# A change to a kernel

A Trainium2 kernel in raw Bass. Each change is traced through the code before it is run; then its result is given, and at the end why.

## The inputs

From the reference program:

~~~python
D_MODEL = 1024
BATCH = 1
SEQ = 256
DEPTH = 2
N_MIXERS = 2
N_A_LAYERS = (DEPTH + N_MIXERS - 1) // N_MIXERS
N_B_LAYERS = DEPTH // N_MIXERS
HG_HEADS = 8
HG_DK = D_MODEL // HG_HEADS
HG_DV = D_MODEL // HG_HEADS
HG_CHUNK = 128
LRU_WIDTH = D_MODEL
LRU_BLOCKS = 4
LRU_BW = LRU_WIDTH // LRU_BLOCKS
CONV_W = 4
CONV_LEFT = 2
LRU_C = 8.0
PEER_HEADS = 8
PEER_NKEYS = 128
PEER_NEXPERTS = PEER_NKEYS * PEER_NKEYS
PEER_DQ = 256
PEER_TOPK = 16
PEER_BLOCK = 128
EPS = 1e-6
DEEPNORM_ALPHA = (2 * DEPTH) ** 0.25
DEEPNORM_BETA = (8 * DEPTH) ** -0.25
LN_EPS = 1e-5
RMS_EPS = 1e-6
NUM_BUCKETS = 32
REL_MAX_DIST = 2048
REL_HEADS = 4
GDN_HEADS = 6
GDN_DK = 128
GDN_DV = 128
GDN_CONV = 4
GDN_CHUNK = 64
GDN_QK = GDN_HEADS * GDN_DK
GDN_V = GDN_HEADS * GDN_DV
SWA_CONFIGS = ((128, 1), (512, 4), (2048, 16))
SWA_GROUPS = len(SWA_CONFIGS)
SWA_HEADS = 4
SWA_HEAD_DIM = 64
SWA_BLOCK = 128
SWA_QKV = SWA_GROUPS * SWA_HEADS * SWA_HEAD_DIM
SWA_OUT = SWA_HEADS * SWA_HEAD_DIM
def setup_inputs(seed=0):
    out = dict(first_inputs(seed))
    for name, value in second_inputs(seed + 1).items():
        if name != "x":
            out[name + "_2"] = value
    return out
def setup_inputs(seed=0):
    import zlib
    import numpy as np
    out = dict(_drawn_inputs(seed))
    spreads = {}
    factors = {'norm_g': 2.822,
     'hg_norm_g': 7.714,
     'lru_b_a': 8.0,
     'lru_b_x': 8.0,
     'rel_bias_2': 5.798,
     'gdn_norm_w_2': 5.396,
     'diff_lambda_2': 8.0,
     'diff_norm_w_2': 7.075,
     'gla_b_gate_2': 7.167,
     'gla_norm_w_2': 7.266,
     'ffn_conv_b_2': 6.584}
    for name, (base, spread) in spreads.items():
        noise = np.random.default_rng([zlib.crc32(name.encode()), seed]).standard_normal(out[name].shape)
        drawn = base * np.exp(spread * noise) if base else spread * noise
        out[name] = jnp.asarray(drawn.astype(out[name].dtype))
    for name, factor in factors.items():
        out[name] = (out[name] * factor).astype(out[name].dtype)
    return out
~~~

## The kernel

This version passes the check below. Parts that the changes do not touch are left out, as marked.

~~~python
import math
from contextlib import ExitStack
import numpy as np
import concourse.bass as bass
from concourse import mybir
F32 = mybir.dt.float32
U32 = mybir.dt.uint32
ALU = mybir.AluOpType
ACT = mybir.ActivationFunctionType
AX = mybir.AxisListType
P = 128
T = 256
TT = T // P
D = 1024
DC = D // P
RING = 8
TILE = 1024
HG_HEADS = 8
LRU_BLOCKS = 4
PEER_HEADS = 8
NKEYS = 128
TOPK = 16
GDN_HEADS = 6
SWA_GROUPS, SWA_HEADS, SWA_DH = 3, 4, 64
SWA_CONFIGS = ((128, 1), (512, 4), (2048, 16))
DIFF_HEADS = 4
GLA_HEADS, GLA_DK = 4, 64
GLA_TAU = 16.0
GATE_RANK = 16
D_FF = 2816
FC = D_FF // P
NUM_BUCKETS, REL_MAX = 32, 2048
LRU_C = 8.0
DEPTH = 2
ALPHA = (2 * DEPTH) ** 0.25
LAM_INIT = 0.8 - 0.6 * math.exp(-0.3)
PAIR_LEVELS = 7
DIAGONAL, CROSS = PAIR_LEVELS, PAIR_LEVELS + 1
SKEW = 512
NEG = -1e30
PARAMS = [
# ... lines 42 to 48 left out
CONSTS = [
    ("ident", P), ("ones", P), ("mean_d", P), ("mean_head", P), ("iota", NKEYS), ("iota16", TOPK),
    ("tri", P), ("strict", P), ("pairs", PAIR_LEVELS * P), ("eps", 2), ("zero", P),
]
SMALL = [("w_ba", DC * 2 * GDN_HEADS), ("w_gd", DC * GATE_RANK), ("w_gate", 2 * P)]
def columns(table):
    at, out = 0, {}
    for name, n in table:
        out[name] = (at, n)
        at += n
    return out, at
STREAM = [
    ("hg_in", 5 * DC), ("hg_out", DC), ("wq0", 2 * PEER_HEADS), ("keys0", 2),
    ("experts0", 2 * NKEYS),
    ("lru_in", 2 * DC), ("lru_gates", 8), ("lru_out", DC),
    ("wq1", 2 * PEER_HEADS), ("keys1", 2), ("experts1", 2 * NKEYS),
    ("even_in", 42), ("even_out", DC), ("up0", 2 * FC), ("down0", FC),
    ("odd_in", 24), ("odd_out", DC), ("up1", 2 * FC), ("down1", FC),
]
STREAM_AT, STREAM_USED = columns(STREAM)
STREAM_TILES = -(-STREAM_USED // RING) * RING
class Tally:
    def __init__(self):
        self.count = {}
    def up(self, sem, by=1):
        self.count[id(sem)] = self.count.get(id(sem), 0) + by
        return self.count[id(sem)]
    def value(self, sem):
        return self.count.get(id(sem), 0)
def wide(ap, *shape):
    return ap.broadcast_to(list(shape))
def over(ap, n):
    return wide(ap.unsqueeze(1), ap.shape[0], n, ap.shape[1])
def build(nc, tiles, ada_in, x_in, params_in, consts_in, small_in, masks_in, lam_in, bias_in, skew, out, stop=99):
# ... lines 83 to 86 left out
    with ctx:
        def sb(name, cols, dt=F32):
            return ctx.enter_context(nc.sbuf_tensor(name, [P, cols], dt))
        sems = {}
        def sem(name):
            if name not in sems:
                sems[name] = ctx.enter_context(nc.semaphore(name))
            return sems[name]
        X = sb("X", DC * T)
        H = sb("H", DC * T)
        ring = sb("ring", RING * TILE)
        BIG = sb("BIG", 128 * T)
        par = sb("par", n_params)
# ... lines 100 to 105 left out
        act_v = sb("act_v", 4 * T)
        inv = sb("inv", T)
        SM = sb("SM", n_small)
        stat = sb("stat", 16)
        PA = ctx.enter_context(nc.psum_tensor("PA", [P, 4 * 512], F32))
        PB = ctx.enter_context(nc.psum_tensor("PB", [P, 4 * 512], F32))
        def p(name, i=0, n=None):
            at, size = pcol[name]
            return par[:, at + i:at + i + (size if n is None else n)]
        def c(name, i=0, n=None):
            at, size = ccol[name]
            return con[:, at + i:at + i + (size if n is None else n)]
        def big(at, n):
            return BIG[:, at:at + n]
        def chunks(ap, t=T):
            return ap.rearrange("p (c t) -> p c t", t=t)
        ident = c("ident")
        TMP = big(120 * T, DC * T)
        loaded = [sem(f"tile_loaded_{i}") for i in range(RING)]
        tile_done = sem("tile_done")
        ada_loaded = [sem(f"ada_loaded_{i}") for i in range(DC)]
        taken = sem("product_taken")
        PRODUCTS = [("hg_in", 5 * DC), ("hg_out", DC), ("wq0", 16), ("lru_in", 16), ("lru_out", DC),
# ... lines 129 to 131 left out
        def product_slot(i):
            return PB[:, (i % 4) * 512:(i % 4) * 512 + T]
        HG = []
# ... lines 135 to 141 left out
        ADA_RING, ADA_SUMS = big(40 * T, DC * TILE), big(72 * T, 12 * D)
        HG_G = big(32 * T, DC * T)
        HG_MIX = big(108 * T, DC * T)
        LRU = dict(xc=big(0, 8 * T), y=big(8 * T, 8 * T),
# ... lines 146 to 148 left out
        EVEN = dict(q=big(0, 6 * T), k=big(6 * T, 6 * T), v=big(12 * T, 6 * T), z=big(18 * T, 6 * T),
# ... lines 150 to 154 left out
                    c=big(105 * T, 6 * T), ct=big(111 * T, 6 * T), p1=big(42 * T, 6 * T),
                    p2=big(117 * T, 6 * T), d0=big(105 * T, 3 * T), r1=big(108 * T, 3 * T),
                    d1=big(111 * T, 3 * T), ba=big(123 * T, 24), g=big(123 * T + 24, 12),
                    beta=big(123 * T + 36, 12), nbeta=big(123 * T + 48, 12),
# ... lines 159 to 162 left out
        ODD = dict(qc=big(0, 4 * T), kc=big(4 * T, 4 * T), vc=big(8 * T, 4 * T), r=big(20 * T, 4 * T),
# ... lines 164 to 167 left out
        GLA = dict(chunks=2, heads=GLA_HEADS, v_made=False, q=big(12 * T, 2 * T), k=big(14 * T, 2 * T),
                   v=big(16 * T, 4 * T), b=big(24 * T, 2 * T), e=big(26 * T, 2 * T),
                   kh=big(28 * T, 2 * T), qh=big(30 * T, 2 * T), at=big(32 * T, 4 * T),
                   ax=big(36 * T, 2 * T), vt=big(38 * T, 4 * T))
        REL, ONEHOT, ROWS = big(0, 512), big(512, SKEW), big(1024, 4 * SKEW)
        MASK_LOW, MASK_SWA, MASK_CAUSAL, MASK_BUCKET = 0, 7 * P, 7 * P + 6 * T, 7 * P + 8 * T
        KEY_SCORES = [big((16 + 8 * t) * T, 8 * T) for t in range(TT)]
        SPARE, CAND, CAND_SPARE, PICK = (big((32 + 8 * i) * T, 8 * T) for i in range(4))
        VAL, IDX, IDX_F = (big((64 + i) * T, T) for i in range(3))
        CVAL, CPOS, HIGH, LOW, HIGH_F, LOW_F, GATE = (big(67 * T + i * P, P) for i in range(7))
        GSUM = big(71 * T, PEER_HEADS)
        def chosen(t, j):
            return big(72 * T + (t * 3 + j) * P, P)
        block = ctx.enter_context(nc.Block())
        @block.sync
        def _(sp):
            w = Tally()
            sp.dma_start(par[:, :], params_in).then_inc(sem("params_loaded"), 16)
            sp.dma_start(X[:, :], x_in).then_inc(sem("x_loaded"), 16)
            sp.dma_start(con[:, :], consts_in).then_inc(sem("consts_loaded"), 16)
            sp.dma_start(SM[:, :], small_in).then_inc(sem("small_loaded"), 16)
            def load(s, n):
                sp.dma_start(ring[:, s * TILE:(s + 1) * TILE], tiles[n]).then_inc(loaded[s], 16)
            for s in range(RING):
                load(s, s)
            ends = {1: "hg_out", 2: "experts0", 3: "lru_out", 4: "experts1", 5: "even_out", 6: "down0"}
            used = sum(STREAM_AT[ends[stop]]) if stop in ends else STREAM_USED
            with sp.Fori(1, -(-used // RING)) as it:
                for s in range(RING):
                    sp.wait_ge(tile_done, it * RING + (s - RING + 1))
                    load(s, it * RING + s)
            sp.wait_ge(sem("result_ready"), w.up(sem("result_ready")))
            sp.dma_start(out, X[:, :]).then_inc(sem("result_stored"), 16)
            sp.wait_ge(sem("result_stored"), w.up(sem("result_stored"), 16))
        @block.tensor
        def _(pe):
            w = Tally()
            mm = nc.tensor.matmul
            def tile(n, it=0):
                pe.wait_ge(loaded[n % RING], (it + (n // RING + 1)) * 16)
                return ring[:, (n % RING) * TILE:(n % RING + 1) * TILE]
            def loop(n, body, peel=0):
                full = n // RING
                if full < 2 + (peel > 0):
                    for i in range(n):
                        body(i, 0)
                    return
                for i in range(RING * peel):
                    body(i, 0)
                with pe.Fori(peel, full) as it:
                    for i in range(RING):
                        body(i, it)
                for i in range(RING * full, n):
                    body(i, 0)
            def linear(name, src):
                r0, n = STREAM_AT[name]
                q0 = product_at[name][0]
                def body(i, it):
                    wt = tile(r0 + i, it)
                    if not isinstance(it, int) or q0 + i >= 4:
                        pe.wait_ge(taken, it * RING + (q0 + i - 3))
                    for k in range(DC):
                        ins = mm(product_slot(q0 + i), wt[:, k * P:(k + 1) * P],
                                 src[:, k * T:(k + 1) * T], start=k == 0, stop=k == DC - 1)
                    ins.then_inc(tile_done, 1)
                loop(n, body, peel=1 if q0 == 0 else 0)
            def all_taken(name):
                q0, n = product_at[name]
                pe.wait_ge(taken, q0 + n)
            def ada(first, last):
                pe.wait_ge(sem("ada_sums_ready"), last)
                for m in range(first * DC, last * DC):
                    ins = mm(PA[:, m:m + 1], ADA_SUMS[:, m * P:(m + 1) * P], c("ones", 0, 1),
                             start=True, stop=True)
                ins.then_inc(sem("ada_psum"), 1)
            def column_sums(squares, mat, dst):
                for k in range(DC):
                    ins = mm(dst, mat, squares[:, k * T:(k + 1) * T], start=k == 0, stop=k == DC - 1)
                return ins
            def rms():
                pe.wait_ge(sem("squares_ready"), w.up(sem("squares_ready")))
                column_sums(TMP, c("mean_d"), PA[:, 0:T]).then_inc(sem("mean_square_ready"), 1)
            def layer_norm():
                pe.wait_ge(sem("x_ready"), w.up(sem("x_ready")))
                column_sums(X[:, :], c("mean_d"), PA[:, 0:T]).then_inc(sem("mean_ready"), 1)
                rms()
            def head_sums(n, src, mat, dst):
                for h in range(n):
                    ins = mm(dst[:, h * T:(h + 1) * T], mat, src[:, h * T:(h + 1) * T],
                             start=True, stop=True)
                return ins
            def decay_attention(cfg):
# ... lines 260 to 262 left out
                def operand(buf, h, ch):
                    lo = (h % per) * rows
                    at = (h // per) * T + ch * P
                    return buf[lo:lo + rows, at:at + P]
# ... lines 267 to 273 left out
                for lev in range(CROSS + 1):
# ... lines 275 to 282 left out
                    for h in range(nh):
                        for ch in range(TT if lev != CROSS else 1):
                            at = (h % per) * 1024 + (h // per * TT + ch if lev != CROSS else h // per) * P
                            ins = mm(dst[:, at:at + P], operand(k_, h, ch),
                                     operand(q_, h, 1 if lev == CROSS else ch), start=True, stop=True)
                    ins.then_inc(sem("decay_scores"), 1)
                pe.wait_ge(sem("decay_masked"), w.up(sem("decay_masked")))
                pe.wait_ge(sem("decay_masked"), w.up(sem("decay_masked")))
                vt, at_, ax = cfg["vt"], cfg["at"], cfg["ax"]
                for h in range(nh):
                    for ch in range(TT):
                        o = PA[:, (h * TT + ch) * P:(h * TT + ch + 1) * P]
                        v_own = vt[:, (h * TT + ch) * P:(h * TT + ch + 1) * P]
                        i = (h % per) * (nh // per) + h // per
                        a_own = at_[:, (i * TT + ch) * P:(i * TT + ch + 1) * P]
                        ins = mm(o, v_own, a_own, start=True, stop=ch == 0)
                        if ch == 1:
                            ins = mm(o, vt[:, h * TT * P:(h * TT + 1) * P], ax[:, i * P:(i + 1) * P],
                                     start=False, stop=True)
                ins.then_inc(sem("decay_out"), 1)
            def peer(layer):
                linear(f"wq{layer}", H)
                all_taken(f"wq{layer}")
                QT = big(0, 16 * T)
                r0, n = STREAM_AT[f"keys{layer}"]
                for i in range(n):
                    kt = tile(r0 + i)
                    for j in range(8):
                        hp = i * 8 + j
                        for t, dst in enumerate((PA, PB)):
                            ins = mm(dst[:, hp * NKEYS:(hp + 1) * NKEYS],
                                     QT[:, hp * T + t * P:hp * T + (t + 1) * P],
                                     kt[:, j * NKEYS:(j + 1) * NKEYS], start=True, stop=True)
                    ins.then_inc(tile_done, 1)
                for t in range(TT):
                    pe.wait_ge(sem("chosen_ready"), w.up(sem("chosen_ready")))
                    for j in range(3):
                        ins = nc.tensor.transpose(PA[:, (t * 3 + j) * P:(t * 3 + j + 1) * P],
                                                  chosen(t, j), ident)
                ins.then_inc(sem("slots_psum"), 1)
                pe.wait_ge(sem("slots_ready"), w.up(sem("slots_ready")))
                g0 = layer * 64
                def group(r, it):
                    pe.wait_ge(sem("onehots_ready"), it * 4 + (g0 + r + 1))
                    if not isinstance(it, int) or g0 + r >= 4:
                        pe.wait_ge(sem("gates_copied"), it * 4 + (g0 + r - 3))
                    for j in range(4):
                        at = ((r % 2) * 4 + j) * P
                        ins = mm(PA[:, (r * 4 + j) * P:(r * 4 + j + 1) * P],
                                 onehot_a[:, at:at + P], onehot_b[:, at:at + P], start=True, stop=True)
                    ins.then_inc(sem("gates_psum"), 1)
                for r in range(4):
                    group(r, 0)
                with pe.Fori(1, 16) as it:
                    for r in range(4):
                        group(r, it)
                pe.wait_ge(sem("gates_copied"), g0 + 64)
                for b in range(4):
                    mm(PA[:, b * 512:(b + 1) * 512], c("zero", 0, P), wide(c("zero", 0, 1), P, 512),
                       start=True, stop=False, skip_group_check=True)
                r0, n = STREAM_AT[f"experts{layer}"]
                w0 = layer * NKEYS
                def up(r, i, it):
                    ut = tile(r0 + i, it)
                    for k in range(DC):
                        ins = mm(PB[:, (r % 4) * 512:(r % 4) * 512 + T], ut[:, k * P:(k + 1) * P],
                                 H[:, k * T:(k + 1) * T], start=k == 0, stop=k == DC - 1)
                    ins.then_inc(tile_done, 1)
                def down(r, i, it, last=False):
                    vt = tile(r0 + i, it)
                    pe.wait_ge(sem("gated_ready"), it * 4 + (w0 + r + 1))
                    for m in range(DC):
                        ins = mm(PA[:, m * T:(m + 1) * T], vt[:, m * P:(m + 1) * P],
                                 act_v[:, (r % 4) * T:(r % 4 + 1) * T], start=False, stop=last,
                                 skip_group_check=True)
                    ins.then_inc(tile_done, 1)
                up(0, 0, 0)
                with pe.Fori(0, NKEYS // 4 - 1) as it:
                    for r in range(4):
                        up(r + 1, 1 + 2 * r, it)
                        down(r, 2 + 2 * r, it)
                j0 = NKEYS - 4
                for r in range(4):
                    if r < 3:
                        up(r + 1, 2 * j0 + 1 + 2 * r, 0)
                    down(j0 + r, 2 * j0 + 2 + 2 * r if r < 3 else n - 1, 0, r == 3)
            def conv_ffn(i):
                linear(f"up{i}", X)
                r0, n = STREAM_AT[f"down{i}"]
                pe.wait_ge(sem("ffn_hidden_ready"), w.up(sem("ffn_hidden_ready")))
                for k in range(n):
                    wt = tile(r0 + k)
                    for m in range(DC):
                        ins = mm(PA[:, m * T:(m + 1) * T], wt[:, m * P:(m + 1) * P],
                                 big(k * T, T), start=k == 0 and m % 2 == 0, stop=k == n - 1,
                                 skip_group_check=True)
                    ins.then_inc(tile_done, 1)
            def bias_rows():
                pe.wait_ge(sem("bias_loaded"), w.up(sem("bias_loaded"), 32))
                for h in range(4):
                    ins = mm(PA[:, h * SKEW:(h + 1) * SKEW], REL[0:32, h * P:(h + 1) * P],
                             ONEHOT[0:32, :], start=True, stop=True)
                ins.then_inc(sem("bias_rows_psum"), 1)
            def even_mixer():
# ... lines 387 to 438 left out
                NM = GDN_HEADS * TT
                def at(i):
                    return slice(i * P, (i + 1) * P)
# ... lines 442 to 498 left out
            def attend(keys, kind):
                n = 0
                for h in range(4):
                    for t in range(TT):
                        S_, W_ = PA[:, 0:1024], PA[:, 1024:2048]
# ... lines 504 to 608 left out
            for i in range(n):
# ... lines 610 to 612 left out
                for j in range(4):
                    m = (i % 2) * 4 + j
                    for k in range(2):
                        ins = mm(PA[:, (i % 2) * 1024 + j * T:(i % 2) * 1024 + (j + 1) * T],
                                 wt[:, (j * 2 + k) * P:(j * 2 + k + 1) * P],
                                 LRU["xc"][:, (2 * (m // 2) + k) * T:(2 * (m // 2) + k + 1) * T],
                                 start=k == 0, stop=k == 1)
                ins.then_inc(tile_done, 1)
            pe.wait_ge(sem("lru_gate_taken"), w.up(sem("lru_gate_taken")))
            pe.wait_ge(sem("lru_gate_taken"), w.up(sem("lru_gate_taken")))
# ... lines 623 to 653 left out
        def _(act):
            w = Tally()
            fn = nc.scalar.activation
            def all_taken(name):
                q0, n = product_at[name]
                act.wait_ge(taken, q0 + n)
            def evacuate(name, dst, func=ACT.Identity, first=0, last=None):
                q0, n = product_at[name]
                r0 = STREAM_AT[name][0]
                last = n if last is None else last
                if q0 + first > 0:
                    act.wait_ge(taken, q0 + first)
                def body(i, it):
                    act.wait_ge(tile_done, it * 8 + (r0 + i + 1))
                    fn(dst[:, bass.ds(it * (8 * T) + (i - first) * T, T)], product_slot(q0 + i),
                       func).then_inc(taken, 1)
# ... lines 670 to 674 left out
                else:
                    full = 0
                for i in range(first + 8 * full, last):
                    body(i, 0)
            def squares(src, dst, name):
                fn(dst, src, ACT.Square).then_inc(sem(name), 1)
            def root(layer_norm=False):
                act.wait_ge(sem("mean_square_ready"), w.up(sem("mean_square_ready")))
                fn(inv[:, :], PA[:, 0:T], ACT.Sqrt,
                   bias=c("eps", 1 if layer_norm else 0, 1)).then_inc(sem("root_ready"), 1)
            def rms():
                squares(X[:, :], TMP, "squares_ready")
                root()
            def layer_norm():
                act.wait_ge(sem("centered"), w.up(sem("centered")))
                squares(X[:, :], TMP, "squares_ready")
                root(True)
            def head_norm(o, sq, n):
                act.wait_ge(sem("heads_ready"), w.up(sem("heads_ready")))
                squares(o, sq, "head_squares")
                act.wait_ge(sem("head_means"), w.up(sem("head_means")))
                fn(sq, PA[:, 0:n * T], ACT.Sqrt, bias=c("eps", 0, 1)).then_inc(sem("head_roots"), 1)
            def decay_attention(cfg):
                n = cfg["heads"] * T
                act.wait_ge(sem("decay_vt_psum"), w.up(sem("decay_vt_psum")))
                fn(cfg["vt"], PA[:, 0:n], ACT.Identity).then_inc(sem("decay_vt_ready"), 1)
                for lev in range(CROSS + 1):
                    if lev == DIAGONAL:
                        continue
                    act.wait_ge(sem("decay_diff"), w.up(sem("decay_diff")))
                    fn(cfg["e"], cfg["e"], ACT.Abs).then_inc(sem("act_step"), 1)
                    act.wait_ge(sem("act_step"), w.up(sem("act_step")))
                    fn(cfg["e"], cfg["e"], ACT.Exp, scale=-1.0).then_inc(sem("decay_exp"), 1)
            def peer(layer):
                evacuate(f"wq{layer}", big(0, 16 * T))
                r0, n = STREAM_AT[f"keys{layer}"]
                act.wait_ge(tile_done, r0 + n)
                for t, src in enumerate((PA, PB)):
                    fn(KEY_SCORES[t], src[:, :], ACT.Identity).then_inc(sem("key_scores"), 1)
                for t in range(TT):
                    act.wait_ge(sem("gate_diff"), w.up(sem("gate_diff")))
                    fn(GATE, GATE, ACT.Exp).then_inc(sem("gate_exp"), 1)
                act.wait_ge(sem("slots_psum"), w.up(sem("slots_psum")))
                fn(slots[:, :].rearrange("p (j t c) -> p t j c", j=3, t=TT),
                   PA[:, 0:6 * P].rearrange("p (t j c) -> p t j c", j=3, t=TT),
                   ACT.Identity).then_inc(sem("slots_ready"), 1)
                g0 = layer * 64
                gates = chunks(BIG[:, :])
                def group(r, it):
                    act.wait_ge(sem("gates_psum"), it * 4 + (g0 + r + 1))
                    fn(gates[:, :, bass.ds(it * 16 + r * 4, 4)],
                       PA[:, r * 512:(r + 1) * 512].rearrange("p (t j) -> p j t", t=4),
                       ACT.Identity).then_inc(sem("gates_copied"), 1)
                with act.Fori(0, 16) as it:
                    for r in range(4):
                        group(r, it)
                r0, n = STREAM_AT[f"experts{layer}"]
                def gelu(r, i, it):
                    act.wait_ge(tile_done, it * 8 + (r0 + i + 1))
                    fn(act_v[:, r * T:(r + 1) * T], PB[:, r * 512:r * 512 + T],
                       ACT.Gelu_apprx_tanh).then_inc(sem("gelu_ready"), 1)
                for r in range(4):
                    gelu(r, max(0, 2 * r - 1), 0)
                with act.Fori(1, NKEYS // 4) as it:
                    for r in range(4):
                        gelu(r, 2 * r - 1, it)
            def conv_ffn(i):
                q0, n = product_at[f"up{i}"]
                act.wait_ge(taken, q0 + FC)
                fn(big(0, FC * T), big(0, FC * T), ACT.Silu).then_inc(sem("gate_silu"), 1)
            def attend(kind, e, dst_chunk):
                groups = 3 if kind == "swa" else 2
                for h in range(4):
                    for t in range(TT):
                        act.wait_ge(sem(kind + "_max"), w.up(sem(kind + "_max")))
                        if kind == "swa":
# ... lines 751 to 774 left out
            def even_mixer():
                e = EVEN
                evacuate("even_in", big(18 * T, 24 * T), first=18)
                qkv = big(0, 18 * T)
                act.wait_ge(taken, product_at["even_in"][0] + 42)
# ... lines 780 to 898 left out
            for i in range(n):
                d, kind, half = i // 4, (i // 2) % 2, i % 2
                act.wait_ge(tile_done, r0 + i + 1)
                for j in range(4):
                    m = half * 4 + j
# ... lines 904 to 942 left out
        def _(dve):
# ... lines 944 to 946 left out
            def all_taken(name):
                q0, n = product_at[name]
                dve.wait_ge(taken, q0 + n)
            def loop(n, body):
                full = n // 8
                if full >= 2:
                    with dve.Fori(0, full) as it:
                        for i in range(8):
                            body(i, it)
                else:
                    full = 0
                for i in range(8 * full, n):
                    body(i, 0)
            def convolve(name, n, dst, weight, taps, shifts, bias):
                q0, r0 = product_at[name][0], STREAM_AT[name][0]
                s0, per = w.value(sem("conv_step")), len(shifts) - 1
                if q0 > 0:
                    dve.wait_ge(taken, q0)
                order = [taps.index(0)] + [i for i in range(len(taps)) if taps[i] != 0]
                def body(i, it):
                    dve.wait_ge(tile_done, it * 8 + (r0 + i + 1))
                    ps = product_slot(q0 + i)
                    for q, tap in enumerate(order):
                        sh = taps[tap]
                        wc = weight(tap)[:, bass.ds(it * 8 + i, 1)]
                        out_ = dst[:, bass.ds(it * (8 * T) + (i * T + max(0, -sh)), T - abs(sh))]
                        src = ps[:, max(0, sh):T - max(0, -sh)]
                        if q:
                            dve.wait_ge(sem("conv_step"), it * (8 * per) + (s0 + i * per + q))
                            ins = stt(out_, src, wc, out_, ALU.mult, ALU.add)
                        elif bias is None:
                            ins = ts(out_, src, wc, None, ALU.mult)
                        else:
                            ins = ts(out_, src, wc, bias[:, bass.ds(it * 8 + i, 1)], ALU.mult, ALU.add)
                        ins.then_inc(sem("conv_step") if q < per else taken, 1)
                loop(n, body)
                w.up(sem("conv_step"), n * per)
            def add_product(name, gate=None):
                q0, n = product_at[name]
                r0 = STREAM_AT[name][0]
                dve.wait_ge(taken, q0)
                for m in range(n):
                    dve.wait_ge(tile_done, r0 + m + 1)
                    add_chunk(m, product_slot(q0 + m), gate).then_inc(taken, 1)
                dve.wait_ge(taken, q0 + n)
                v.tensor_copy(stat[:, 15:16], X[:, 0:1]).then_inc(sem("x_ready"), 1)
            def add_chunk(m, src, gate):
                xm = X[:, m * T:(m + 1) * T]
                if gate is None:
                    return stt(xm, xm, ALPHA, src, ALU.mult, ALU.add)
                return stt(xm, src, gate[:, m:m + 1], xm, ALU.mult, ALU.add)
            def add_sums(stream, gate=None):
                r0, n = STREAM_AT[stream]
                dve.wait_ge(tile_done, r0 + n)
                for m in range(DC):
                    ins = add_chunk(m, PA[:, m * T:(m + 1) * T], gate)
                ins.then_inc(sem("x_ready"), 1)
            def modulation(layer, sub, part):
                at = (layer * 6 + sub * 3 + part) * DC
                return mod[:, at:at + DC]
            def gains(layer, sub):
                at = 8 + (layer * 2 + sub) * DC
                return coef[:, at:at + DC]
            def ada(first, last):
                def part(g):
                    for k in range(DC):
# ... lines 1013 to 1023 left out
                with dve.Fori(first, last) as g:
                    part(g)
            def modulate(first, last):
                dve.wait_ge(sem("ada_psum"), w.up(sem("ada_psum")))
                cols = slice(first * DC, last * DC)
# ... lines 1029 to 1038 left out
            def normalize(dst, gain, shift, name):
                dve.wait_ge(sem("root_ready"), w.up(sem("root_ready")))
                v.reciprocal(inv[:, :], inv[:, :]).then_inc(sem("dve_step"), 1)
                dve.wait_ge(sem("dve_step"), w.up(sem("dve_step")))
                tt(chunks(dst), chunks(X[:, :]), over(inv[:, :], DC), ALU.mult).then_inc(sem("dve_step"), 1)
                dve.wait_ge(sem("dve_step"), w.up(sem("dve_step")))
                for k in range(DC):
# ... lines 1046 to 1055 left out
            def layer_norm(i):
                dve.wait_ge(sem("mean_ready"), w.up(sem("mean_ready")))
                tt(chunks(X[:, :]), chunks(X[:, :]), over(PA[:, 0:T], DC), ALU.subtract)\
                    .then_inc(sem("centered"), 1)
                dve.wait_ge(sem("centered"), w.up(sem("centered")))
                normalize(X[:, :], p("ln_g", i * DC, DC), p("ln_b", i * DC, DC), "x_normed")
# ... lines 1062 to 1076 left out
            def cumulate(cfg):
                for i in range(cfg["chunks"]):
                    ins = v.tensor_tensor_scan(cfg["b"][:, i * T:(i + 1) * T], wide(c("ones", 0, 1), P, T),
                                               cfg["e"][:, i * T:(i + 1) * T], 0.0, ALU.mult, ALU.add)
                ins.then_inc(sem("dve_step"), 1)
                dve.wait_ge(sem("dve_step"), w.up(sem("dve_step")))
# ... lines 1083 to 1086 left out
                def by_rows(x, n):
                    return x.rearrange("p (r n c) -> p r n c", r=per, n=n)
                def diff(lev):
                    size = 2 << lev if lev < DIAGONAL else T
                    bv, ev = (x.rearrange("p (n l) -> p n l", l=size) for x in (b, e))
                    ref = bv[:, :, size // 2 - 1:size // 2]
                    tt(ev, bv, wide(ref, P, b.shape[1] // size, size), ALU.subtract)\
                        .then_inc(sem("decay_diff"), 1)
                v.memset(cfg["at"], 0.0).then_inc(sem("dve_step"), 1)
# ... lines 1096 to 1121 left out
                def row(a, i):
                    return a[:, i * width:(i + 1) * width]
# ... lines 1124 to 1136 left out
            def peer(layer):
                nh, hk = PEER_HEADS, PEER_HEADS * TOPK
                idx, cpos, high, low = (x.bitcast(U32) for x in (IDX, CPOS, HIGH, LOW))
                dve.wait_ge(sem("key_scores"), w.up(sem("key_scores"), TT))
                for t in range(TT):
                    top16(KEY_SCORES[t], SPARE, 2 * nh, NKEYS, VAL, idx)
# ... lines 1143 to 1156 left out
                    ids = IDX_F.rearrange("p (h s a) -> p h s a", s=2, a=TOPK)
                    for side, rank in enumerate((HIGH_F, LOW_F)):
                        pick = PICK.rearrange("p (n a) -> p n a", a=TOPK)
                        tt(pick, wide(rank.unsqueeze(2), P, hk, TOPK), over(c("iota16"), hk),
# ... lines 1161 to 1178 left out
                dve.wait_ge(sem("slots_ready"), w.up(sem("slots_ready")))
                g0 = layer * 64
                def group(r, it):
                    if not isinstance(it, int) or g0 + r >= 2:
                        dve.wait_ge(sem("gates_psum"), it * 4 + (g0 + r - 1))
                    for j in range(4):
                        at = ((r % 2) * 4 + j) * P
                        tok = it * 16 + (r * 4 + j)
                        ts(onehot_a[:, at:at + P], c("iota"), slots[:, bass.ds(tok, 1)],
                           slots[:, bass.ds(tok + 2 * T, 1)], ALU.is_equal, ALU.mult)
                        ins = ts(onehot_b[:, at:at + P], c("iota"), slots[:, bass.ds(tok + T, 1)],
                                 None, ALU.is_equal)
                    ins.then_inc(sem("onehots_ready"), 1)
                for r in range(4):
                    group(r, 0)
                with dve.Fori(1, 16) as it:
                    for r in range(4):
                        group(r, it)
                w0 = layer * NKEYS
                def gated(r, it):
                    dve.wait_ge(sem("gelu_ready"), it * 4 + (w0 + r + 1))
                    a = act_v[:, r * T:(r + 1) * T]
                    tt(a, a, BIG[:, bass.ds(it * (4 * T) + r * T, T)], ALU.mult)\
                        .then_inc(sem("gated_ready"), 1)
                with dve.Fori(0, NKEYS // 4) as it:
                    for r in range(4):
                        gated(r, it)
                add_sums(f"experts{layer}", modulation(layer, 1, 2))
            def conv_ffn(i):
                wt = [p("ffn_conv_w", i * 132 + tap * 44, 44) for tap in range(3)]
                convolve(f"up{i}", 2 * FC, BIG[:, :], lambda tap: wt[tap], [-2, -1, 0], [0] * 3,
                         p("ffn_conv_b", i * 44, 44))
                all_taken(f"up{i}")
                dve.wait_ge(sem("gate_silu"), w.up(sem("gate_silu")))
                tt(big(0, FC * T), big(0, FC * T), big(FC * T, FC * T), ALU.mult)\
                    .then_inc(sem("ffn_hidden_ready"), 1)
                add_sums(f"down{i}")
            def attend(kind, e):
                groups = 3 if kind == "swa" else 2
                pr = chunks(e["prob"])
                for h in range(4):
                    for t in range(TT):
                        dve.wait_ge(sem(kind + "_scores"), w.up(sem(kind + "_scores")))
                        bias = over(e["bias"][:, (t * 4 + h) * T:(t * 4 + h + 1) * T], groups)
                        src = chunks(PA[:, 0:3 * T]) if kind == "swa" else chunks(PA[:, 0:1024], 512)[:, :, 0:T]
                        stt(pr, src, SWA_DH ** -0.5, bias, ALU.mult, ALU.add)\
                            .then_inc(sem(kind + "_scores_taken"), 1)
# ... lines 1226 to 1330 left out
                def blocks(lev):
                    tt(c3, n3, over(e["low"][:, lev * P:(lev + 1) * P], 12), ALU.mult)
                    return tt(ct3, nt3, over(c("pairs", lev * P, P), 12), ALU.mult)
# ... lines 1334 to 1534 left out
            def load_ada(k, g):
                pool.dma_start(ADA_RING[:, k * TILE:(k + 1) * TILE], ada_in[g, k])\
                    .then_inc(ada_loaded[k], 16)
# ... lines 1538 to 1543 left out
            def attention_bias(dst, n_tiles=TT):
                for t in range(n_tiles):
                    src = bass.AP(skew.tensor, 255 - P * t, [[4 * SKEW - 1, P], [SKEW, 4], [1, T]])
                    pool.dma_start(dst[:, t * 4 * T:(t + 1) * 4 * T].rearrange("p (h k) -> p h k", h=4),
                                   src).then_inc(sem("attention_tables_loaded"), 16)
# ... lines 1549 to 1572 left out
def constants():
# ... lines 1574 to 1579 left out
    parts = {
        "ident": eye, "ones": ones, "mean_d": ones / D, "mean_head": ones / P,
        "iota": np.tile(i, (P, 1)), "iota16": np.tile(np.arange(TOPK), (P, 1)),
        "tri": s <= t, "strict": s < t, "pairs": np.concatenate(pairs, 1),
        "eps": np.tile([1e-6, 1e-5], (P, 1)), "zero": np.zeros((P, P)),
# ... lines 1585 to 1588 left out
    swa = np.zeros((TT, P, SWA_GROUPS, T), np.float32)
    for g, (window, dil) in enumerate(SWA_CONFIGS):
        ok = (dist >= 0) & (dist % dil == 0) & (dist // dil <= window // dil)
        swa[:, :, g] = np.where(ok, 0.0, NEG).reshape(TT, P, T)
    causal = np.where(dist >= 0, 0.0, NEG).reshape(TT, P, T)
    dd = np.maximum(255 - np.arange(SKEW), 0)
    exact = NUM_BUCKETS // 2
# ... lines 1596 to 1601 left out
    low = np.concatenate([m.T for m in pairs], 1)
    masks = np.concatenate([low, swa.transpose(1, 0, 2, 3).reshape(P, -1),
                            causal.transpose(1, 0, 2).reshape(P, -1), onehot], 1)
    return consts, np.ascontiguousarray(masks, np.float32)
def tiles_of(w):
    k, m = w.shape
    return w.reshape(k // P, P, m // P, P).transpose(2, 1, 0, 3).reshape(m // P, P, -1)
def column_chunks(v):
    return v.reshape(-1, P).T
def lay_out(a):
    a = {k: np.asarray(v) for k, v in a.items()}
    f = np.float32
    tiles = np.zeros((STREAM_TILES, P, TILE), f)
    def put(name, arr):
        at, n = STREAM_AT[name]
        tiles[at:at + n] = arr
    for l in range(2):
        put(f"wq{l}", tiles_of(a["peer_w_q"][l]))
        put(f"keys{l}", a["peer_keys"][l].reshape(2, 8, NKEYS, P).transpose(0, 3, 1, 2).reshape(2, P, TILE))
        at, n = STREAM_AT[f"experts{l}"]
        up = a["peer_u"][l].reshape(NKEYS, NKEYS, DC, P).transpose(1, 3, 2, 0)
        down = a["peer_v"][l].reshape(NKEYS, NKEYS, D).transpose(1, 0, 2)
        tiles[at] = up[0].reshape(P, TILE)
        tiles[at + 1:at + n - 2:2] = up[1:].reshape(NKEYS - 1, P, TILE)
        tiles[at + 2:at + n - 1:2] = down[:-1]
        tiles[at + n - 1] = down[-1]
        put(f"up{l}", tiles_of(a["ffn_w_up_2"][l]))
        put(f"down{l}", a["ffn_w_down_2"][l].reshape(FC, P, D))
    put("hg_in", tiles_of(a["hg_w_in"][0]))
    put("hg_out", tiles_of(a["hg_w_out"][0]))
    put("lru_in", tiles_of(a["lru_w_in"][0]))
    put("lru_out", tiles_of(a["lru_w_out"][0]))
    g = np.stack([a["lru_w_a"][0], a["lru_w_x"][0]], 1)
    g = g.reshape(2, 2, 2, 2, 2, P, 2, P)
    put("lru_gates", g.transpose(0, 1, 2, 5, 3, 6, 4, 7).reshape(8, P, TILE))
    we, wo = a["w_in_even_2"][0], a["w_in_odd_2"][0]
    nba = 4 * GDN_HEADS * P
    put("even_in", tiles_of(np.concatenate([we[:, :nba], we[:, nba + 12:]], 1)))
    put("even_out", tiles_of(a["w_out_even_2"][0]))
    put("odd_in", tiles_of(wo[:, :24 * P]))
    put("odd_out", tiles_of(a["w_out_odd_2"][0]))
    vec = {
        "c": a["c"], "norm_g": a["norm_g"], "b_ada": a["b_ada"], "hg_lb": a["hg_lb"],
# ... lines 1645 to 1652 left out
    for n in ("gdn_dt_bias", "gdn_a_log"):
        cols[n] = np.repeat(a[n + "_2"].reshape(1, GDN_HEADS), P, 0)
    for n, size in PARAMS:
        assert cols[n].shape == (P, size), (n, cols[n].shape)
    params = np.concatenate([cols[n] for n, _ in PARAMS], 1)
    def by_rows(w):
        return w.reshape(DC, P, -1).transpose(1, 0, 2).reshape(P, -1)
    gate = np.zeros((P, 2 * P), f)
    gate[:GATE_RANK] = a["gla_w_gate_2"][0]
# ... lines 1662 to 1664 left out
    consts, masks = constants()
    x = a["x"][0].reshape(T, DC, P).transpose(2, 1, 0).reshape(P, -1)
    lam = np.repeat(a["diff_lambda_2"][0].reshape(1, -1), P, 0)
    ada = a["w_ada"].reshape(2, DC, P, 6, D).transpose(0, 3, 1, 2, 4).reshape(12, DC, P, D)
    return {"tiles": tiles, "ada": ada, "x": x, "params": params, "consts": consts, "small": small, "masks": masks,
            "lam": lam, "bias": bias.reshape(P, -1)}
ORDER = ["tiles", "ada", "x", "params", "consts", "small", "masks", "lam", "bias"]
def kernel(**inputs):
    import concourse.bacc as _bacc
    from concourse.bass_utils import run_bass_kernel_spmd as _run
    nc = _bacc.Bacc("TRN2", target_bir_lowering=False, num_devices=1)
    arrays = {n: np.ascontiguousarray(v) for n, v in lay_out(inputs).items()}
    args = [nc.dram_tensor(n, arrays[n].shape, F32, kind="ExternalInput").ap() for n in ORDER]
    skew = nc.dram_tensor("skew", (P, 4 * SKEW), F32, kind="Internal").ap()
    out = nc.dram_tensor("out", (P, DC * T), F32, kind="ExternalOutput").ap()
    build(nc, *args, skew, out)
    r = _run(nc, [arrays], core_ids=[0])
    got = r.results[0]["out"]
    return np.ascontiguousarray(got.reshape(P, DC, T).transpose(2, 1, 0).reshape(1, T, D))
~~~

## The check

Each version is built for the chip and then run in the instruction-level simulator with its race detector on. The run must end, and the outputs must be finite and agree with the reference within bounds. A version can fail by a data race, a semaphore race, a deadlock, NaN or inf, wrong values, a read of memory that it has not written, or a refusal by the build. The simulator fills memory that was never written with NaN and refuses most reads of bytes that still belong to an earlier tile.

## Change 1, to the kernel above

~~~diff
--- before.py
+++ after.py
@@ -20,6 +20,8 @@
 PEER_HEADS = 8
 NKEYS = 128
 TOPK = 16
+EARLY = 52
+MAIN = NKEYS - EARLY
 GDN_HEADS = 6
 SWA_GROUPS, SWA_HEADS, SWA_DH = 3, 4, 64
 SWA_CONFIGS = ((128, 1), (512, 4), (2048, 16))
@@ -59,9 +61,10 @@
     return out, at
 STREAM = [
     ("hg_in", 5 * DC), ("hg_out", DC), ("wq0", 2 * PEER_HEADS), ("keys0", 2),
-    ("experts0", 2 * NKEYS),
+    ("early0", EARLY), ("experts0", 2 * MAIN), ("late0", EARLY),
     ("lru_in", 2 * DC), ("lru_gates", 8), ("lru_out", DC),
-    ("wq1", 2 * PEER_HEADS), ("keys1", 2), ("experts1", 2 * NKEYS),
+    ("wq1", 2 * PEER_HEADS), ("keys1", 2),
+    ("early1", EARLY), ("experts1", 2 * MAIN), ("late1", EARLY),
     ("even_in", 42), ("even_out", DC), ("up0", 2 * FC), ("down0", FC),
     ("odd_in", 24), ("odd_out", DC), ("up1", 2 * FC), ("down1", FC),
 ]
@@ -190,7 +193,7 @@
                 sp.dma_start(ring[:, s * TILE:(s + 1) * TILE], tiles[n]).then_inc(loaded[s], 16)
             for s in range(RING):
                 load(s, s)
-            ends = {1: "hg_out", 2: "experts0", 3: "lru_out", 4: "experts1", 5: "even_out", 6: "down0"}
+            ends = {1: "hg_out", 2: "late0", 3: "lru_out", 4: "late1", 5: "even_out", 6: "down0"}
             used = sum(STREAM_AT[ends[stop]]) if stop in ends else STREAM_USED
             with sp.Fori(1, -(-used // RING)) as it:
                 for s in range(RING):
@@ -314,6 +317,18 @@
                                      QT[:, hp * T + t * P:hp * T + (t + 1) * P],
                                      kt[:, j * NKEYS:(j + 1) * NKEYS], start=True, stop=True)
                     ins.then_inc(tile_done, 1)
+                pe.wait_ge(sem("key_scores"), TT * (layer + 1))
+                r0, n = STREAM_AT[f"early{layer}"]
+                e0 = layer * EARLY
+                def early(i, it):
+                    ut = tile(r0 + i, it)
+                    if not isinstance(it, int) or e0 + i >= 4:
+                        pe.wait_ge(sem("early_gelu"), it * RING + (e0 + i - 3))
+                    for k in range(DC):
+                        ins = mm(PB[:, (i % 4) * 512:(i % 4) * 512 + T], ut[:, k * P:(k + 1) * P],
+                                 H[:, k * T:(k + 1) * T], start=k == 0, stop=k == DC - 1)
+                    ins.then_inc(tile_done, 1)
+                loop(n, early, peel=1)
                 for t in range(TT):
                     pe.wait_ge(sem("chosen_ready"), w.up(sem("chosen_ready")))
                     for j in range(3):
@@ -326,6 +341,7 @@
                     pe.wait_ge(sem("onehots_ready"), it * 4 + (g0 + r + 1))
                     if not isinstance(it, int) or g0 + r >= 4:
                         pe.wait_ge(sem("gates_copied"), it * 4 + (g0 + r - 3))
+                        pe.wait_ge(sem("gates_folded"), it * 4 + (g0 + r - 3))
                     for j in range(4):
                         at = ((r % 2) * 4 + j) * P
                         ins = mm(PA[:, (r * 4 + j) * P:(r * 4 + j + 1) * P],
@@ -337,35 +353,45 @@
                     for r in range(4):
                         group(r, it)
                 pe.wait_ge(sem("gates_copied"), g0 + 64)
+                pe.wait_ge(sem("gates_folded"), g0 + 64)
                 for b in range(4):
                     mm(PA[:, b * 512:(b + 1) * 512], c("zero", 0, P), wide(c("zero", 0, 1), P, 512),
                        start=True, stop=False, skip_group_check=True)
                 r0, n = STREAM_AT[f"experts{layer}"]
-                w0 = layer * NKEYS
+                w0 = layer * MAIN
                 def up(r, i, it):
                     ut = tile(r0 + i, it)
                     for k in range(DC):
                         ins = mm(PB[:, (r % 4) * 512:(r % 4) * 512 + T], ut[:, k * P:(k + 1) * P],
                                  H[:, k * T:(k + 1) * T], start=k == 0, stop=k == DC - 1)
                     ins.then_inc(tile_done, 1)
-                def down(r, i, it, last=False):
+                def down(r, i, it):
                     vt = tile(r0 + i, it)
                     pe.wait_ge(sem("gated_ready"), it * 4 + (w0 + r + 1))
                     for m in range(DC):
                         ins = mm(PA[:, m * T:(m + 1) * T], vt[:, m * P:(m + 1) * P],
-                                 act_v[:, (r % 4) * T:(r % 4 + 1) * T], start=False, stop=last,
+                                 act_v[:, (r % 4) * T:(r % 4 + 1) * T], start=False, stop=False,
                                  skip_group_check=True)
                     ins.then_inc(tile_done, 1)
                 up(0, 0, 0)
-                with pe.Fori(0, NKEYS // 4 - 1) as it:
+                with pe.Fori(0, MAIN // 4 - 1) as it:
                     for r in range(4):
                         up(r + 1, 1 + 2 * r, it)
                         down(r, 2 + 2 * r, it)
-                j0 = NKEYS - 4
+                j0 = MAIN - 4
                 for r in range(4):
                     if r < 3:
                         up(r + 1, 2 * j0 + 1 + 2 * r, 0)
-                    down(j0 + r, 2 * j0 + 2 + 2 * r if r < 3 else n - 1, 0, r == 3)
+                    down(j0 + r, 2 * j0 + 2 + 2 * r if r < 3 else n - 1, 0)
+                r1, n1 = STREAM_AT[f"late{layer}"]
+                def late(i, it):
+                    vt = tile(r1 + i, it)
+                    for m in range(DC):
+                        ins = mm(PA[:, m * T:(m + 1) * T], vt[:, m * P:(m + 1) * P],
+                                 BIG[:, bass.ds(it * (RING * T) + (MAIN + i) * T, T)], start=False,
+                                 stop=i == n1 - 1, skip_group_check=True)
+                    ins.then_inc(tile_done, 1)
+                loop(n1, late)
             def conv_ffn(i):
                 linear(f"up{i}", X)
                 r0, n = STREAM_AT[f"down{i}"]
@@ -711,9 +737,24 @@
                 act.wait_ge(tile_done, r0 + n)
                 for t, src in enumerate((PA, PB)):
                     fn(KEY_SCORES[t], src[:, :], ACT.Identity).then_inc(sem("key_scores"), 1)
-                for t in range(TT):
+                r0, n = STREAM_AT[f"early{layer}"]
+                def early(first, last):
+                    def body(i, it):
+                        act.wait_ge(tile_done, it * 8 + (r0 + i + 1))
+                        fn(BIG[:, bass.ds(it * (8 * T) + (MAIN + i) * T, T)],
+                           PB[:, (i % 4) * 512:(i % 4) * 512 + T],
+                           ACT.Gelu_apprx_tanh).then_inc(sem("early_gelu"), 1)
+                    full = (last - first) // 8
+                    with act.Fori(0, full) as it:
+                        for i in range(8):
+                            body(first + i, it)
+                    for i in range(first + 8 * full, last):
+                        body(i, 0)
+                for t, (first, last) in enumerate(((0, 24), (24, 40))):
+                    early(first, last)
                     act.wait_ge(sem("gate_diff"), w.up(sem("gate_diff")))
                     fn(GATE, GATE, ACT.Exp).then_inc(sem("gate_exp"), 1)
+                early(40, n)
                 act.wait_ge(sem("slots_psum"), w.up(sem("slots_psum")))
                 fn(slots[:, :].rearrange("p (j t c) -> p t j c", j=3, t=TT),
                    PA[:, 0:6 * P].rearrange("p (t j c) -> p t j c", j=3, t=TT),
@@ -722,8 +763,8 @@
                 gates = chunks(BIG[:, :])
                 def group(r, it):
                     act.wait_ge(sem("gates_psum"), it * 4 + (g0 + r + 1))
-                    fn(gates[:, :, bass.ds(it * 16 + r * 4, 4)],
-                       PA[:, r * 512:(r + 1) * 512].rearrange("p (t j) -> p j t", t=4),
+                    fn(gates[:, 0:MAIN, bass.ds(it * 16 + r * 4, 4)],
+                       PA[:, r * 512:(r + 1) * 512].rearrange("p (t j) -> p j t", t=4)[:, 0:MAIN, :],
                        ACT.Identity).then_inc(sem("gates_copied"), 1)
                 with act.Fori(0, 16) as it:
                     for r in range(4):
@@ -735,7 +776,7 @@
                        ACT.Gelu_apprx_tanh).then_inc(sem("gelu_ready"), 1)
                 for r in range(4):
                     gelu(r, max(0, 2 * r - 1), 0)
-                with act.Fori(1, NKEYS // 4) as it:
+                with act.Fori(1, MAIN // 4) as it:
                     for r in range(4):
                         gelu(r, 2 * r - 1, it)
             def conv_ffn(i):
@@ -1189,21 +1230,34 @@
                         ins = ts(onehot_b[:, at:at + P], c("iota"), slots[:, bass.ds(tok + T, 1)],
                                  None, ALU.is_equal)
                     ins.then_inc(sem("onehots_ready"), 1)
+                gates = chunks(BIG[:, :])
+                def fold(g, it):
+                    dve.wait_ge(sem("gates_psum"), it * 4 + (g0 + g + 1))
+                    dst = gates[:, MAIN:, bass.ds(it * 16 + g * 4, 4)]
+                    bank = PA[:, (g % 4) * 512:(g % 4 + 1) * 512]
+                    tt(dst, bank.rearrange("p (t j) -> p j t", t=4)[:, MAIN:, :], dst, ALU.mult)\
+                        .then_inc(sem("gates_folded"), 1)
+                dve.wait_ge(sem("early_gelu"), (layer + 1) * EARLY)
                 for r in range(4):
                     group(r, 0)
+                    if r >= 2:
+                        fold(r - 2, 0)
                 with dve.Fori(1, 16) as it:
                     for r in range(4):
                         group(r, it)
-                w0 = layer * NKEYS
+                        fold(r - 2, it)
+                fold(62, 0)
+                fold(63, 0)
+                w0 = layer * MAIN
                 def gated(r, it):
                     dve.wait_ge(sem("gelu_ready"), it * 4 + (w0 + r + 1))
                     a = act_v[:, r * T:(r + 1) * T]
                     tt(a, a, BIG[:, bass.ds(it * (4 * T) + r * T, T)], ALU.mult)\
                         .then_inc(sem("gated_ready"), 1)
-                with dve.Fori(0, NKEYS // 4) as it:
+                with dve.Fori(0, MAIN // 4) as it:
                     for r in range(4):
                         gated(r, it)
-                add_sums(f"experts{layer}", modulation(layer, 1, 2))
+                add_sums(f"late{layer}", modulation(layer, 1, 2))
             def conv_ffn(i):
                 wt = [p("ffn_conv_w", i * 132 + tap * 44, 44) for tap in range(3)]
                 convolve(f"up{i}", 2 * FC, BIG[:, :], lambda tap: wt[tap], [-2, -1, 0], [0] * 3,
@@ -1622,9 +1676,11 @@
         up = a["peer_u"][l].reshape(NKEYS, NKEYS, DC, P).transpose(1, 3, 2, 0)
         down = a["peer_v"][l].reshape(NKEYS, NKEYS, D).transpose(1, 0, 2)
         tiles[at] = up[0].reshape(P, TILE)
-        tiles[at + 1:at + n - 2:2] = up[1:].reshape(NKEYS - 1, P, TILE)
-        tiles[at + 2:at + n - 1:2] = down[:-1]
-        tiles[at + n - 1] = down[-1]
+        tiles[at + 1:at + n - 2:2] = up[1:MAIN].reshape(MAIN - 1, P, TILE)
+        tiles[at + 2:at + n - 1:2] = down[:MAIN - 1]
+        tiles[at + n - 1] = down[MAIN - 1]
+        put(f"early{l}", up[MAIN:].reshape(EARLY, P, TILE))
+        put(f"late{l}", down[MAIN:])
         put(f"up{l}", tiles_of(a["ffn_w_up_2"][l]))
         put(f"down{l}", a["ffn_w_down_2"][l].reshape(FC, P, D))
     put("hg_in", tiles_of(a["hg_w_in"][0]))
~~~

### Trace

1. The hunks, in order.
 - Constants: EARLY=52, MAIN=76.
 - STREAM: each 256-tile expert run becomes early (52), experts (152) and late (52). `ends` is renamed to the late runs.
 - PE peer: a wait on `key_scores`, then an early loop into PB banks i%4 that waits on `early_gelu`. `group` and the pre-zero step also wait on `gates_folded`. The main loops shrink to 76, and a late loop uses BIG as moving operand.
 - ACT peer: early GELUs go into BIG chunks 76..127 around the two gate exps. The gate copy is cut to chunks 0:76, and the gelu loop to 18 trips.
 - DVE peer: `fold` multiplies PA's columns 76.. into BIG, with `w0` and loop counts at MAIN. `add_sums` reads the late run.
 - lay_out: the tile order is changed to match.

2. Does the stream still line up? hg_in 40 + hg_out 8 + wq0 16 + keys0 2 = 66. early0 is 66..117, experts0 118..269, late0 270..321, and the old run was also 66..321. With n=152, `tiles[at + 1:at + n - 2:2]` takes offsets 1..149, which is 75 places for `up[1:MAIN]`. The next slice takes 2..150, 75 places for `down[:MAIN - 1]`, and 151 gets `down[75]`. `up[MAIN:]` and `down[MAIN:]` hold 52 tiles each. Layout agrees.

3. PE early loop: `loop(n, early, peel=1)` has full=6, which is not below 3. So 0..7 are peeled, Fori(1,6) covers 8..47, and the tail is 48..51. Bank reuse: i=4 waits early_gelu 1. Trip it=1, i=0 is chunk 8 and waits 8+0-3=5, so chunk 4, the last user of bank 0, has been read. Tail i=51 waits 48, covering chunk 47. Layer 1 has e0=52, so i=0 waits 49, which layer 0 already reached; its real guard on PB is `pe.wait_ge(sem("key_scores"), TT * (layer + 1))` = 4, after ACT's copy of PB. Each bank is 512 fp32, so PE and ACT touch different banks while overlapping.

4. ACT early: (0,24) gives 3 trips, (24,40) 2, and (40,52) 1 trip (40..47) plus tail 48..51. The wait `it * 8 + (r0 + i + 1)` for chunk 24, it=1, i=0 gives r0+33, which is chunk 32; the destination is (76+24+8)T = chunk 108. Top chunk is 76+51=127, inside BIG. A one-trip Fori is unusual here, yet the printed lines show nothing against it.

5. What lives in BIG at 76T and above during the early phase? `chosen` ends at 72T+6*128 = 75T, GSUM lies at 71T, and CVAL through GATE end at 70.5T. PICK ends at 64T. TMP (120T) and HG_MIX (108T) belong to earlier phases, finished before H feeds wq. ADA_SUMS reaches 120T, and PE's ada matmuls precede on PE, so ACT's tile_done wait follows them. The regions are disjoint.

6. Can the early phase deadlock? PE stalls around chunk 28 while ACT waits on the first `gate_diff`. DVE's need for that is key_scores alone in the printed lines (part of its peer is left out, and that part is not altered). DVE then gets gate_exp, ACT runs 24..39, takes the second exp, and runs 40..51. PE finishes chunk 51 and only then waits on `chosen_ready`. The SP refill needs only tile_done. No cycle.

7. Fold indices. Prologue: group 0, 1, 2, fold 0, group 3, fold 1. At it=1, r=0: `fold(-2, 1)` waits 4+g0-2+1 = g0+3, token 16-8=8, bank -2%4=2. That is group 2. A middle trip, it=8, r=2: fold(0,8) is group 32, token 128, bank 0, wait g0+33. Last trip it=15, r=3 is group 61. Then fold(62,0) and fold(63,0) use tokens 248 and 252, banks 2 and 3. All 64 groups are covered once.

8. Do PE and DVE interlock there? PE group n waits folded n-3 (fold n-4 complete). DVE issues that fold before group n-1. DVE group n waits gates_psum n-1, which is group n-2's matmuls, needing folded n-5. fold(n-2) waits the same n-1. Progress always exists. Layer 1 begins with folded at 64 against a wait of 61, and PA is then guarded by slots_ready.

9. Is fold legal and correctly fed? One PSUM input, one SBUF input, SBUF output: the Trainium skill's PSUM page allows VectorE one PSUM tensor input. The view is [P, 52, 4] on both sides, with identical in-place addresses. `dve.wait_ge(sem("early_gelu"), (layer + 1) * EARLY)` covers the ACT writes: 52, then 104. The ACT copies write chunks 0..75 only, so no overlap with folds.

10. Do ACT and DVE meet in one PA bank? ACT's `group` copy and DVE's `fold` for group n both start from gates_psum ≥ g0+n+1 and read one bank. Nothing orders them. The Trainium skill's PSUM page states that reads by two engines in one bank × quadrant collide too. DVE runs the onehots of group n+2, eight instructions, between that count and fold n, while ACT makes one copy of 304 elements. Usually the copy ends first, but a lag in ACT could make them meet. In the sense of written data there is no race: both only read, and the next write waits on both counters. This stays open as a possible conflict on some schedules.

11. Main loop: Fori(0,18) runs down 0..71; j0=72; ups at offsets 145, 147, 149; downs at 146, 148, 150, 151. ACT's last gelu: it=18, r=3 waits r0+144+6, which is offset 149. Counts per layer are 76 for gelu_ready and gated_ready, matching w0=layer*MAIN. PB bank 0 is free for `up(0, 0, 0)` because DVE's early_gelu wait precedes the onehots that PE awaited.

12. Late loop: 6 trips and tail 48..51. `BIG[:, bass.ds(it * (RING * T) + (MAIN + i) * T, T)]` ends at 127T+256 = 128T. Stop is true only at i=51. Data: `pe.wait_ge(sem("gates_folded"), g0 + 64)` precedes the zeroing, so folds have landed, and with the `gates_copied` wait before it PA is free. Accumulation continues without start onto the zero matmuls' bits. A register offset for the moving operand is new on PE among the printed lines; the SBUF operand shape is ordinary.

13. Does anything overwrite BIG 76T+ while late matmuls read? DVE's `add_sums` waits tile_done at the late run's end and then raises x_ready, and the following norm needs the new X. The pool's waits are left out, so its table loads cannot be checked.

14. Weighing: indices, counts, tile order and dependencies agree. The one concern is the read-read bank meeting in step 10, possible rather than certain, with no data hazard in it. The riskiest new access is the late matmul's read of folded BIG, closed by the `gates_folded` wait at g0+64. The forecast is a pass, with a bank conflict as the main alternative.

Verdict before the run: it passes the check (chance of passing: 73 in 100).

### Result

The version failed with a data race.

~~~text
PsumBankConflict: PSUM bank conflict (core 0): Activation READ(PA) and the earlier DVE READ(PA) both use PSUM bank 0, partitions 0-31, and nothing orders them: the earlier instruction is DVE instruction #563 and engine Activation is only synchronized with DVE instructions through #546.
Prior Instruction I-7216 : DVE TensorTensor wait:S[gates_psum]>=1 out=[dt.float32@BIG_set+19456:[[32768, 128], [256, 52], [1, 4]]] in=[dt.float32@PA_set+76:[[2048, 128], [1, 52], [128, 4]], dt.float32@BIG_set+19456:[[32768, 128], [256, 52], [1, 4]]] op=AluOpType.mult  update:S[gates_folded]++1
Current Instruction I-5447 : ACT Activation out=[dt.float32@BIG_set:R[Activation_tmp_5445][[32768, 128], [256, 76], [1, 4]]] in=[dt.float32@PA_set:[[2048, 128], [1, 76], [128, 4]], 0, 1, 0] func=ActivationFunctionType.Identity  update:S[gates_copied]++1
~~~

## Trying a fix

Step 10 found this: fold 0, which waits only for `gates_psum` at 1, and ACT's group copy (304 elements) both read PA bank 0. The repair must order them; waiting in `fold` on the matching `gates_copied` count also implies `gates_psum`, and no ACT step then waits for DVE.

~~~diff
--- before.py
+++ after.py
@@ -1233,5 +1233,5 @@
                 gates = chunks(BIG[:, :])
                 def fold(g, it):
-                    dve.wait_ge(sem("gates_psum"), it * 4 + (g0 + g + 1))
+                    dve.wait_ge(sem("gates_copied"), it * 4 + (g0 + g + 1))
                     dst = gates[:, MAIN:, bass.ds(it * 16 + g * 4, 4)]
                     bank = PA[:, (g % 4) * 512:(g % 4 + 1) * 512]
~~~

Fold n now starts after copy n, which itself followed group n's matmuls. Copy n+4 reuses the bank only after PE has waited for fold n, so both directions are ordered. ACT's copy waits only for PE, and PE's group n needs copies and folds no later than n-3 (counting those that DVE passes before group n's onehots), so no cycle arises. `gates_copied` reaches g0+64 for the last fold. The remaining risk is a hidden fault in the late matmuls or the left-out pool waits. Chance of passing: 82 in 100.

The patched version passed the check.

The pass confirms that ordering copy n before fold n removes the reported conflict; the patched version was not run on a chip. It cures the fault and gives up overlap of a fold, and the DVE work behind it, with its copy. "no ACT step then waits for DVE" is too wide: ACT's copy waits through PE on `pe.wait_ge(sem("onehots_ready"), it * 4 + (g0 + r + 1))`, which DVE raises.

## Why change 1 failed

The Trainium skill's PSUM page forbids ScalarE and VectorE to access one bank × quadrant at once, reads against reads included. Before the change only ACT read these gate banks at this stage, so a wait on the matmuls was enough. On a chip, an overlap gives error 1004 and mostly wrong data; whether the reads overlap in time there is not run.

The trace in hindsight. Step 10 found the exact pair and said "Nothing orders them", then set it aside with "In the sense of written data there is no race: both only read". It had just cited the page that counts reads against reads as collisions. It also leaned on timing, "Usually the copy ends first", though no printed wait makes the copy end first: eight onehot instructions in between are not an order. That count is also false for the last two folds: `fold(62, 0)` and `fold(63, 0)` come after the loop with no onehots between their `gates_psum` counts and the reads. Step 14 repeated this as "possible rather than certain". The missing order is the same on every schedule, and the two `gates_psum` waits showed it before the run. The final forecast should have been a failure by a bank conflict between ACT and DVE.

The progress argument of step 8 is sound, but it concerns PE against DVE and does not order ACT against DVE. The deciding recounts in steps 2, 3, 7, 11 and 12 hold, and the patched version passed with those counts unchanged.

To carry over. When a change adds a second engine's read of a PSUM bank that another engine already reads, look for an order between the two reads, by a direct wait or through another engine. Where both touch one quadrant of the bank, a shared wait on the producing matmul alone leaves a bank conflict, even with disjoint columns.
